# A change to a kernel

A Trainium2 kernel in Tile. Each change is traced through the code before it is run; then its result is given, and at the end why.

## The inputs

From the reference program:

~~~python
D_MODEL = 1024
BATCH = 1
SEQ = 256
DEPTH = 2
GRID_W = 64
CTX_LEN = 256
EPS = 1e-6
F32 = jnp.float32
D_MIX = D_MODEL
N_MIXERS = 4
D_GROUP = D_MIX // N_MIXERS
HY_ORDER = 2
HY_HEADS = 4
HY_SHORT = 3
HY_EMB = 33
HY_BANDS = (HY_EMB - 1) // 2
HY_FFN = 64
HY_TARGET = 1e-2
HY_FAST_PCT = 0.3
HY_SLOW_PCT = 1.5
GM_CHUNK = 128
GM_HEADS = 4
CV_WIDTH = 31
CV_GROUPS = 4
MLA_HEADS = 4
MLA_NOPE = 64
MLA_ROPE = 32
MLA_V = 64
MLA_Q_RANK = 192
MLA_KV_RANK = 128
ROPE_BASE = 10000.0
ATTN_BLOCK = 128
N_EXPERTS = 16
N_EXPERT_GROUPS = 4
EXPERTS_PER_GROUP = N_EXPERTS // N_EXPERT_GROUPS
TOP_K = 2
GROUP_SCORE_TOPK = 2
D_EXPERT = 512
HY_COLS = (HY_ORDER + 1) * D_GROUP
GM_COLS = 2 * D_GROUP
CV_COLS = 2 * D_GROUP
MQ_COLS = MLA_Q_RANK
MKV_COLS = MLA_KV_RANK + MLA_ROPE
HY_OFF = 0
GM_OFF = HY_OFF + HY_COLS
CV_OFF = GM_OFF + GM_COLS
MQ_OFF = CV_OFF + CV_COLS
MKV_OFF = MQ_OFF + MQ_COLS
IN_COLS = MKV_OFF + MKV_COLS
kernel_name = "hybrid_hymba_flow_block"
~~~

The reference program's inputs, by name, type and shape:

~~~text
x: float32 [1, 256, 1024]
c: float32 [1, 1024]
ctx: float32 [1, 256, 1024]
c_ctx: float32 [1024]
ada_w: float32 [2, 1024, 6144]
ada_b: float32 [2, 6144]
norm1_g: float32 [2, 1024]
norm2_g: float32 [2, 1024]
w_in: float32 [2, 1024, 2144]
hy_short_w: float32 [2, 3, 768]
hy_short_b: float32 [2, 768]
hy_f_w1: float32 [2, 33, 64]
hy_f_b1: float32 [2, 64]
hy_f_freq: float32 [2, 64]
hy_f_w2: float32 [2, 64, 64]
hy_f_b2: float32 [2, 64]
hy_f_w3: float32 [2, 64, 1024]
hy_bias: float32 [2, 2, 256]
gm_ln_g: float32 [2, 256]
gm_ln_b: float32 [2, 256]
gm_ws: float32 [2, 4, 128, 128]
gm_bs: float32 [2, 4, 128]
cv_dw_w: float32 [2, 31, 256]
cv_dw_b: float32 [2, 256]
cv_ln_g: float32 [2, 256]
cv_ln_b: float32 [2, 256]
mla_qa_norm: float32 [2, 192]
w_uq: float32 [2, 192, 384]
mla_kva_norm: float32 [2, 128]
w_ukv: float32 [2, 128, 512]
mix_norm_g: float32 [2, 1024]
w_out: float32 [2, 1024, 1024]
w_router: float32 [1024, 16]
router_bias: float32 [16]
exp_w_gate: float32 [2, 16, 1024, 512]
exp_w_up: float32 [2, 16, 1024, 512]
exp_w_down: float32 [2, 16, 512, 1024]
final_norm_g: float32 [1024]
~~~

## The kernel

This version passes the check below. Parts that the changes do not touch are left out, as marked.

~~~python
import math
from contextlib import ExitStack
import numpy as np
import concourse.bass as bass
import concourse.tile as tile
from concourse import mybir
from concourse._compat import with_exitstack
F32 = mybir.dt.float32
F32R = mybir.dt.float32r
I32 = mybir.dt.int32
AF = mybir.ActivationFunctionType
OP = mybir.AluOpType
AX = mybir.AxisListType
ET = mybir.EngineType
PSUM = bass.MemoryType.PSUM
DRAM = bass.MemoryType.DRAM
D = 1024
L = 256
NE = 16
EPS = 1e-6
CH = 2048
RING = 2
ARING = 3
WIDE, WIDER = (3, 3), (4, 4)
BANKS = {"tp": 1, "md": 1, "pj": 2, "sc": 2, "ob": 2}
ORDER = (0, 1, 6, 7, 4, 5, 2, 3)
MANUAL = {ET.PE}
SLOTS = (24, 24)
BLK = 64
QSCALE = 1.0 / math.sqrt(96.0)
TWO_PI_HI = 6.28125
TWO_PI_LO = 2.0 * math.pi - 6.28125
MAGIC = 12582912.0
PI_IN = 3.1415925
T_CONST, T_CONST2 = 9.0, 17.0
T_X = (14.3, 15.8, 22.0, 23.5)
T_ADA = (7.5, 13.0, 20.5, 26.0, 29.0, 32.0, 38.0, 41.0)
def _offsets(parts):
    at, out = 0, {}
    for name, n in parts:
        out[name] = (at, n)
        at += n
    return out, at
CONST, NCONST = _offsets([
# ... lines 45 to 48 left out
NFIRST, NLATE = CONST["df"][0], CONST["upper"][0]
FCONST, NFCONST = _offsets([("kx0", 256), ("ki0", 256), ("dec", 512)])
PAR, NPAR = _offsets([
# ... lines 52 to 55 left out
FPAR, NFPAR = _offsets([("fq", 1), ("b1", 1), ("b2", 1), ("w1", 64), ("w2", 64), ("pad", 125), ("zt", 256),
                        ("w3", 1024)])
MISC, NMISC = _offsets([("ct", 256), ("n1g", 16), ("n2g", 16), ("adab", 192), ("wr", 256), ("rb", 16)])
PIECES = ["ckv", "mix", "cq0", "cva0", "cvb0", "hv0", "hv1", "hx0", "hx1", "cva1", "cvb1", "hx2", "hx3",
          "gmu0", "gmu1", "gv0", "gv1"]
class Loom:
    def __init__(self):
        self.t, self.tasks, self.events, self.spent = 0.0, [], {}, 0.0
    def add(self, gen, rank):
        self.tasks.append([rank, len(self.tasks), gen, self.t, None])
    def fire(self, name, delay=0.0):
        self.events[name] = self.t + self.spent + delay
# ... lines 68 to 96 left out
def hybrid_block_kernel(ctx: ExitStack, tc: tile.TileContext, xin, const, fconst, par, fpar, misc, fng,
                        ada, win, wout, exps, out, dump=None, upto=99):
    nc = tc.nc
    P = 128
    kc = ctx.enter_context(tc.tile_pool(name="kc", bufs=1))
    ring = ctx.enter_context(tc.tile_pool(name="ring", bufs=1))
    psp = ctx.enter_context(tc.tile_pool(name="psp", bufs=1, space=PSUM))
    drp = ctx.enter_context(tc.tile_pool(name="drp", bufs=1, space=DRAM))
    def right(name, bufs=1):
        return tc.tile_pool(name=name, bufs=bufs, side="right")
    def bank(tag="tp"):
        return psp.tile([P, 512], F32, name="b_" + tag, tag=tag, bufs=BANKS[tag])
    class Ring:
        def __init__(self, pool, size, tag):
            self.pool, self.size, self.tag, self.users = pool, size, tag, []
    class Stream:
        def __init__(self, *rings):
            self.rings = list(rings)
            self.plan, self.held = [], {}
            self.emitted = self.taken = self.done_ = 0
        def pump(self, most=1 << 30):
            while self.emitted < len(self.plan) and most:
# ... lines 119 to 129 left out
                w = r.pool.tile([P, CH], F32, name="w", tag=r.tag, bufs=r.size)
# ... lines 131 to 134 left out
        def take(self, *spec):
            assert self.plan[self.taken] == spec, (self.plan[self.taken], spec)
            self.taken += 1
            return self.held.pop(self.taken - 1)
        def done(self, n=1):
            self.done_ += n
            self.pump()
    def source(kind, l, a):
        if kind == "ada":
            return ada[l * 24 + a]
        if kind == "win":
            return win[l, :, a * CH:min((a + 1) * CH, 17 * D)]
        if kind == "wout":
            return wout[l * 4 + a]
        return exps[l * NE * 6 + a]
# ... lines 150 to 158 left out
    def mm(out_, lhsT, rhs, **kw):
        n = 1
        for d in rhs.shape[1:]:
            n *= d
        cols = lhsT.shape[1]
        tiles = (4 if cols <= 32 else 2 if cols <= 64 else 1) if "tile_position" in kw else 1
        if lhsT.dtype == F32:
            loom.spent += max(n * 4 / 2400.0, 0.21) / tiles
        else:
            loom.spent += max(n / 2400.0, 0.06)
        nc.tensor.matmul(out_, lhsT=lhsT, rhs=rhs, **kw)
    def transpose(out_, in_, idn):
        loom.spent += 0.215
        nc.tensor.transpose(out_, in_, idn)
    def open_wide(name, size, mods_too=True):
        main.rings.append(Ring(ctx_wide.enter_context(tc.tile_pool(name=name, bufs=size)), size, "w"))
        if mods_too:
            main.rings.append(Ring(ring, ARING, "m"))
        main.pump()
    def close_wide():
        del main.rings[1:]
        ctx_wide.close()
    ctx_wide = ExitStack()
    cst = kc.tile([P, NCONST], F32, name="cst")
    msc = kc.tile([P, NMISC], F32, name="msc")
    def C(name, a=0, b=None):
        at, n = CONST[name]
        return cst[:, at + a:at + (n if b is None else b)]
    def MS(name, a=0, b=None):
        at, n = MISC[name]
        return msc[:, at + a:at + (n if b is None else b)]
    ident = C("ident")
    ones = C("ones")
    mT = [kc.tile([P, 6, 8, 2], F32, name=f"mT{l}") for l in range(2)]
    half = kc.tile([P, 1], F32, name="half")
    nc.gpsimd.memset(half, -0.5)
    def inv_sqrt(pool, src, n, tag):
        r = pool.tile([P] + list(src.shape[1:]), F32, name=tag)
        nc.vector.tensor_scalar(r, src, 1.0 / n, EPS, op0=OP.mult, op1=OP.add)
        nc.gpsimd.tensor_tensor(r, r, half.to_broadcast(list(r.shape)) if len(r.shape) == 2 else
                                half[:, None, :].to_broadcast(list(r.shape)), op=OP.pow)
        return r
    rr = {"n": 0}
    def copy(dst, src):
        rr["n"] += 1
        if rr["n"] % 2:
            nc.scalar.activation(dst, src, AF.Copy)
        else:
            nc.vector.tensor_copy(dst, src)
    rowp = ctx.enter_context(tc.tile_pool(name="rowp", bufs=2))
    rp = ctx.enter_context(tc.tile_pool(name="rp", bufs=1))
    def mod_cols(l, a):
# ... lines 211 to 218 left out
        r = rowp.tile([P, L], F32, name="rows")
# ... lines 220 to 224 left out
        at = l * 96 + a * 4
        nc.vector.tensor_tensor(mT[l][:, v, 2 * i:2 * i + 2].rearrange("p q c -> p (q c)"), b[:, :4],
                                MS("adab", at, at + 4), op=OP.add)
    def mod_first():
        for a, t in zip(ada_first, T_ADA):
            yield ("at", t)
            yield from mod_cols(0, a)
            loom.fire(f"mod{a}", 0.5)
    def mod_rest():
        yield "h"
        for l, cols in ((0, ada_rest), (1, ada_first + ada_rest)):
            for a in cols:
                yield from mod_cols(l, a)
                yield 2.5
    def bcast(v, h, c):
        b = bank("ob")
        for q in range(4):
            nc.tensor.matmul(b[:, q * P:(q + 1) * P], lhsT=v[:, 4 * h + q, c:c + 1].to_broadcast([P, P]), rhs=ident,
                             start=True, stop=True)
        return b
    hbuf = drp.tile([512, D], F32, name="hbuf")
    ybuf = drp.tile([1024, D], F32, name="ybuf")
    kbuf = drp.tile([P, 5, 512], F32, name="kbuf")
# ... lines 248 to 251 left out
        def sine(src, b0):
            a = slot("sna")
            n = a[:64, L:]
            a = a[:64, :L]
            nc.vector.tensor_scalar(a, src, fs[:64, b0:b0 + 1], fs[:64, 0:1], op0=OP.add, op1=OP.mult)
            nc.vector.tensor_scalar(n, a, 1.0 / (2.0 * math.pi), MAGIC, op0=OP.mult, op1=OP.add)
            nc.vector.tensor_scalar(n, n, -MAGIC, None, op0=OP.add)
            nc.vector.scalar_tensor_tensor(a, n, -TWO_PI_HI, a, op0=OP.mult, op1=OP.add)
            nc.vector.scalar_tensor_tensor(a, n, -TWO_PI_LO, a, op0=OP.mult, op1=OP.add)
            nc.vector.tensor_scalar(a, a, PI_IN, -PI_IN, op0=OP.min, op1=OP.max)
            nc.scalar.activation(n, a, AF.Sin)
            return n
# ... lines 264 to 308 left out
        def spectrum(i, mat, src):
            b = bank("sc")
            for tt in range(2):
                mm(b, lhsT=mat(tt), rhs=src[tt].rearrange("p o c -> p (o c)"), start=(tt == 0), stop=(tt == 1))
            nc.vector.tensor_mul(KS[i], b, rn)
# ... lines 314 to 327 left out
    def mix(l):
        T = 4 if l == 0 else 2
        N = T * P
        S = N // L
        with ExitStack() as mctx:
# ... lines 333 to 338 left out
            def slot(name):
                return sl.tile([P, 512], F32, name=name, tag="sl")
            def seg(ap, w=L):
                return ap.rearrange("p (s t) -> p s t", t=w)
            pr = pp.tile([P, NPAR], F32, name="pr")
            def R(name, a=0, b=None):
                at, n = PAR[name]
                return pr[:, at + a:at + (n if b is None else b)]
            KS = [pp.tile([P, 512], F32, name=f"KS{i}") for i in range(5)]
            xs = []
            loom.events.clear()
            if l == 0:
                for t in range(4):
                    xres[t] = xp.tile([P, D], F32, name=f"x{t}")
                fs = [slot("fs") for _ in range(2)]
                w3 = [wp.tile([P, D], F32, name="w3", tag="wh") for _ in range(2)]
                fc = wp.tile([P, D], F32, name="fc", tag="wl")
# ... lines 356 to 380 left out
                def late_loads():
                    yield ("at", 33.0)
                    zero = slot("zero")
                    nc.gpsimd.memset(zero, 0.0)
                    nc.gpsimd.dma_start(ybuf.rearrange("(p r) (a d) -> p (r a) d", p=P, d=512),
                                        zero[:, None, :].to_broadcast([P, 16, 512]))
                    main.pump()
                    nc.sync.dma_start(pr, par[l])
                    nc.sync.dma_start(cst[:, NLATE:], const[:, NLATE:])
# ... lines 390 to 395 left out
            hh = hp.tile([P, 8, 512], F32R, name="hh", tag="hh")
            hl = hp.tile([P, 8, 512], F32R, name="hl", tag="hl")
            def norm():
                ss = sm.tile([P, 4, 2], F32, name="ss", bufs=1)
                for t in range(4):
# ... lines 401 to 405 left out
                    s1 = sm.tile([P, 1], F32, name="s1")
# ... lines 407 to 417 left out
                aT = sm.tile([P, 8, 2], F32, name="aT", bufs=1)
# ... lines 419 to 453 left out
            def split(src, n=D):
                wh = wp.tile([P, D], F32R, name="wh", tag="wh")
                wl = wp.tile([P, D], F32R, name="wl", tag="wl")
                nc.scalar.activation(wh[:, :n], src, AF.Copy)
                nc.gpsimd.tensor_tensor(wl[:, :n], src, wh[:, :n].bitcast(F32), op=OP.subtract)
                return wh, wl
            def mm3(dst, lhs, rhs, first, last, shared=False):
                for i, (a, b_) in enumerate(((0, 0), (1, 0), (0, 1))):
                    mm(dst, lhsT=lhs[a], rhs=rhs[b_], start=first and i == 0, stop=last and i == 2,
                       skip_group_check=shared)
# ... lines 464 to 482 left out
            def tok_bcast(r, g, width):
                b = bank()
                for t in range(width // P):
                    mm(b[:, t * P:(t + 1) * P], lhsT=r[:, g, t:t + 1].to_broadcast([P, P]), rhs=ident,
                       start=True, stop=True)
                return b
# ... lines 489 to 494 left out
            def into(t_, n):
                def f(b):
                    nc.scalar.activation(t_[:, :n], b[:, :n], AF.Copy)
                return f
            def short(i):
                def f(b):
                    zt = slot("zc")
                    z = seg(zt[:, :N])
                    p = seg(b[:, :N])
                    nc.scalar.activation(z, p, AF.Identity, bias=R("hsb", i, i + 1),
                                         scale=R("hsw", i * 3 + 1, i * 3 + 2))
                    nc.vector.scalar_tensor_tensor(z[:, :, 1:], p[:, :, :L - 1], R("hsw", i * 3, i * 3 + 1),
                                                   z[:, :, 1:], op0=OP.mult, op1=OP.add)
                    nc.vector.scalar_tensor_tensor(z[:, :, :L - 1], p[:, :, 1:], R("hsw", i * 3 + 2, i * 3 + 3),
                                                   z[:, :, :L - 1], op0=OP.mult, op1=OP.add)
                    zc[i] = zt
                return f
            def gate_a(i):
                def f(b):
                    gl = sm.tile([P, S, L + 30], F32, name="gl", bufs=2)
                    nc.gpsimd.memset(gl[:, :, 0:15], 0.0)
                    nc.gpsimd.memset(gl[:, :, L + 15:L + 30], 0.0)
                    nc.scalar.activation(gl[:, :, 15:L + 15], seg(b[:, :N]), AF.Copy)
                    gates[i] = gl
                return f
            def gate_b(i):
                def f(b):
                    sg = slot("sg")
                    nc.scalar.activation(sg[:, :N], b[:, :N], AF.Sigmoid)
                    gl = gates[i]
                    nc.gpsimd.tensor_tensor(gl[:, :, 15:L + 15], gl[:, :, 15:L + 15], seg(sg[:, :N]), op=OP.mult)
                    act_ = slot("cacc")
                    ac = seg(act_[:, :N])
                    nc.vector.tensor_scalar(ac, gl[:, :, 0:L], R("cvw", i * 31, i * 31 + 1), R("cvb", i, i + 1),
                                            op0=OP.mult, op1=OP.add)
                    cacc[i] = act_
                    gates[i] = ac, gl
                    loom.fire(f"gate{i}", 2.0)
                return f
            def taps(i):
                yield f"gate{i}"
                ac, gl = gates[i]
                for j in range(1, 31):
                    nc.vector.scalar_tensor_tensor(ac, gl[:, :, j:j + L], R("cvw", i * 31 + j, i * 31 + j + 1),
                                                   ac, op0=OP.mult, op1=OP.add)
                    if j % 2 == 0:
                        yield 2.0 if l == 0 else 1.2
                loom.fire(f"cvb{i}", 1.0)
            def gelu_u(i):
                def f(b):
                    g = slot("gu")
                    nc.scalar.activation(g[:, :N], b[:, :N], AF.Gelu_apprx_tanh)
                    gu[i] = g
                return f
# ... lines 549 to 556 left out
            def products():
                yield "h"
                w = None
                for j, name in enumerate(PIECES):
# ... lines 561 to 576 left out
                    else:
                        kh = int(name[2])
                        if not kh:
                            vb.extend(bank("pj") for _ in range(T // 2))
                        for t in range(T):
                            ts_ = slice(t * P, (t + 1) * P)
                            for k in range(4):
                                ks = slice(k * L, (k + 1) * L)
                                kk = 4 * kh + k
                                mm3(vb[t // 2][:, (t % 2) * L:(t % 2 + 1) * L], (hh[:, kk, ts_], hl[:, kk, ts_]),
                                    (wh[:, ks], wl[:, ks]), kk == 0 and t % 2 == 0, kk == 7 and t % 2 == 1, True)
                            if t == 1:
                                yield 0.0
# ... lines 590 to 593 left out
            def attention():
# ... lines 595 to 630 left out
                def qproj(m, n):
                    b = bank()
                    mm(b[:, :n], lhsT=R("uq", m * P, (m + 1) * P), rhs=cq0[:, :n], start=True, stop=False)
                    mm(b[:, :n], lhsT=R("uq", 512 + m * P, 512 + (m + 1) * P)[:64], rhs=mixs[:64, :n],
                       start=False, stop=True)
                    return b
# ... lines 637 to 651 left out
                yield 1.5
                ob = [bank("ob") for _ in range(2)]
                def unit(s, h, qt):
                    k0 = s * L
                    nk = 512 - k0
                    q0 = s * L + qt * P
                    b = bank("sc")
                    o_ = 64 * (h % 2)
                    mm(b[:, :nk], lhsT=qn[h // 2][o_:o_ + 64, q0:q0 + P], rhs=kn[h // 2][o_:o_ + 64, k0:],
# ... lines 661 to 663 left out
                    mx = sm.tile([P, 3], F32, name="mx", bufs=6)
# ... lines 665 to 678 left out
                    for k in range(nk // P):
                        kk = k0 // P + k
                        mm(ob[h // 2][64 * (h % 2):64 * (h % 2) + 64, q0:q0 + P],
                           lhsT=va[kk // 2][:, (kk % 2) * L + h * 64:(kk % 2) * L + (h + 1) * 64],
                           rhs=pT[:, k * P:(k + 1) * P], start=(k == 0), stop=(k == nk // P - 1),
# ... lines 684 to 686 left out
                while jobs or live:
                    if jobs and len(live) < 2:
                        live.append([unit(*jobs.pop(0)), loom.t])
                    live.sort(key=lambda x: x[1])
                    u = live[0]
                    if u[1] > loom.t:
                        yield u[1] - loom.t
                        continue
                    try:
                        d = next(u[0])
# ... lines 697 to 701 left out
                for i in range(2):
                    y = slot("ya")
                    copy(y[:, :N], ob[i][:, :N])
                    ya.append(y)
                yield 1.0
                yield from group(3, ya)
            cur = []
            def hyena():
# ... lines 710 to 712 left out
                for o in range(2):
# ... lines 714 to 724 left out
                    Y = {}
                    def KB(i):
                        return KS[i][:, o * L:(o + 1) * L][:, None, :].to_broadcast([P, S, L])
                    for m in range(2):
                        U = []
                        for f in (m, 2 + m):
                            b = bank("sc")
                            for tt in range(2):
                                mm(b[:, :N], lhsT=C("df", tt * 512 + f * P, tt * 512 + (f + 1) * P),
# ... lines 734 to 749 left out
                    for i in range(2):
                        b = bank("sc")
                        for s in range(S):
                            for j, m in enumerate((0, 2, 1, 3)):
# ... lines 754 to 762 left out
            def conv_out(i):
# ... lines 764 to 785 left out
                yield 1.5
                loom.fire(f"cv{i}")
            def conv_norm():
                yield "cv0"
                yield "cv1"
                yield from group(2, [cacc[0], cacc[1]])
            def spatial():
                yield "gv1"
                vn = []
                for m in range(T // 2):
                    v2 = slot("vn")
                    nc.scalar.activation(v2, vb[m], AF.Gelu_apprx_tanh)
                    for t in range(2):
                        v = v2[:, t * L:(t + 1) * L]
                        st = sm.tile([P, 6], F32, name="st")
                        nc.vector.bn_stats(st, v)
                        mv = sm.tile([P, 2], F32, name="mv")
                        nc.vector.bn_aggr(mv, st)
                        r = inv_sqrt(sm, mv[:, 1:2], 1.0, "rv")
                        nc.vector.tensor_scalar(v, v, mv[:, 0:1], r, op0=OP.subtract, op1=OP.mult)
# ... lines 806 to 823 left out
            def group(g, ys):
                r = yield from tok_inv([[(y, P, N) for y in ys]], L, "ry")
                b = tok_bcast(r, 0, N)
                for i in range(2):
                    if dump is not None:
                        dump(f"raw{l}_{g}_{i}", ys[i][:, :N])
                    y = slot("y32")
                    nc.vector.scalar_tensor_tensor(y[:, :N], ys[i][:, :N], R("mixg", 2 * g + i, 2 * g + i + 1), b[:, :N],
                                                   op0=OP.mult, op1=OP.mult)
                    ys32[2 * g + i] = y
                yield 1.5
            loom.add(norm(), 0)
            if upto > 1:
# ... lines 837 to 845 left out
                loom.add(products(), 8)
            with tc.manual_schedule(engines=MANUAL):
                loom.run("h")
            with tc.manual_schedule(engines={ET.PE}):
                loom.run()
            if upto <= 1:
                vctx.close()
                return
            yh = hp.tile([P, 8, 512], F32R, name="yh", tag="hh")
            yl = hp.tile([P, 8, 512], F32R, name="yl", tag="hl")
# ... lines 856 to 861 left out
            if l:
                hp2 = ctx_wide.enter_context(tc.tile_pool(name="hx", bufs=1))
                hx = [hp2.tile([P, T, D], F32R, name=n) for n in ("hxh", "hxl")]
            open_wide(f"wide{l}", WIDE[l])
            with tc.manual_schedule(engines={ET.PE}):
                return project(l, T, S, yh, yl, split, mm3, hx)
    def project(l, T, S, yh, yl, split, mm3, hx):
        N = T * P
        V = nc.vector
        with ExitStack() as pctx:
            sb = pctx.enter_context(right(f"sb{l}"))
            ar = sb.tile([P, 8, 2], F32, name="ar")
# ... lines 874 to 877 left out
            wra = sb.tile([P, S, 8, 32], F32, name="wra")
            sw = sb.tile([P, S, 16], F32, name="sw")
# ... lines 880 to 886 left out
            a2, s2 = [[sb.tile([P, D], F32, name=f"{n}{c}") for c in range(S)] for n in ("a2", "s2")]
            ssq = sb.tile([P, T, 4], F32, name="ssq")
            lg = bank("md")
            def after(q, bs_, g1):
                qs = slice(q * L, (q + 1) * L)
                for t in range(T):
                    o = sb.tile([P, L], F32, name="o", bufs=3)
                    V.tensor_mul(o, bs_[t // 2][:, (t % 2) * L:(t % 2 + 1) * L], g1[:, t // 2])
                    (nc.gpsimd if t % 2 else V).tensor_tensor(xres[t][:, qs], xres[t][:, qs], o, op=OP.add)
                    nc.scalar.activation(sb.tile([P, L], F32, name="junk", bufs=2), xres[t][:, qs], AF.Square,
                                         accum_out=ssq[:, t, q:q + 1])
                for j in range(2):
                    k = 2 * q + j
                    b = bank("ob")
                    for t in range(T):
                        nc.tensor.transpose(b[:, t * P:(t + 1) * P], xres[t][:, k * P:(k + 1) * P], ident)
                    hk = sb.tile([P, N], F32, name="hk", bufs=2)
                    copy(hk, b[:, :N])
                    g = 32 * (k % 4)
                    for c in range(S):
                        cs = slice(c * L, (c + 1) * L)
                        nc.tensor.matmul(lg[g:g + 32, cs], lhsT=wra[:, c, k, :], rhs=hk[:, cs],
                                         start=(k < 4 and c == 0), stop=(k >= 4 and c == S - 1), tile_position=(0, g),
                                         skip_group_check=True)
            late = None
            for q in range(4):
                w = main.take("wout", l, q)
                bs_ = [bank(("pj", "sc")[q % 2]) for _ in range(T // 2)]
                g1 = sb.tile([P, S, L], F32, name="g1", bufs=2)
                b = bank()
# ... lines 917 to 923 left out
                for j, kk in enumerate(ORDER):
                    wh, wl = pieces[kk // 4]
                    ks = slice((kk % 4) * L, (kk % 4 + 1) * L)
                    for t in range(T):
                        ts_ = slice(t * P, (t + 1) * P)
                        mm3(bs_[t // 2][:, (t % 2) * L:(t % 2 + 1) * L], (yh[:, kk, ts_], yl[:, kk, ts_]),
                            (wh[:, ks], wl[:, ks]), j == 0 and t % 2 == 0, j == 7 and t % 2 == 1, True)
                main.done()
                if late:
# ... lines 933 to 938 left out
            after(*late)
            if dump is not None:
                for t in range(T):
                    dump(f"xmid{l}_{t}", xres[t])
            def rt(name, *shape):
                return rp.tile([P, 4] + list(shape), F32, name=name, tag=name)[:, :T]
# ... lines 945 to 947 left out
            lgs = sb.tile([P, N], F32, name="lgs")
            V.tensor_copy(lgs, lg[:, :N])
            b = bank()
            for t in range(T):
                nc.tensor.matmul(b[:, t * 16:(t + 1) * 16], lhsT=lgs[:, t * P:(t + 1) * P], rhs=C("stk"),
                                 start=True, stop=True)
            sc = rt("sc", 16)
            for t in range(T):
                V.scalar_tensor_tensor(sc[:, t], b[:, t * 16:(t + 1) * 16], r2[:, t:t + 1], sw[:, t // 2],
                                       op0=OP.mult, op1=OP.add)
            nc.scalar.activation(sc, sc, AF.Sigmoid)
            for t in range(T):
                h = sb.tile([P, D], F32, name="hf", bufs=2)
# ... lines 961 to 966 left out
                else:
                    nc.scalar.dma_start(hbuf[t * P:(t + 1) * P, :], h)
                if dump is not None:
                    dump(f"hf{l}_{t}", h)
            sel = rt("sel", 16)
            V.tensor_tensor(sel, sc, MS("rb")[:, None, :].to_broadcast([P, T, 16]), op=OP.add)
            s4 = sel.rearrange("p t (g e) -> p t g e", e=4)
            m1, n1, m2, n2_, gs = rt("m1", 4), rt("n1", 4), rt("m2", 4), rt("n2", 4), rt("gs", 4)
# ... lines 975 to 984 left out
            def first_max(dst, vals, weights, n):
                V.tensor_reduce(red, vals, axis=AX.X, op=OP.max)
                V.tensor_tensor(dst, vals, red.to_broadcast([P, T, n]), op=OP.is_equal)
                V.tensor_tensor(dst, dst, weights[:, None, :].to_broadcast([P, T, n]), op=OP.mult)
                V.tensor_reduce(red, dst, axis=AX.X, op=OP.max)
                V.tensor_tensor(dst, dst, red.to_broadcast([P, T, n]), op=OP.is_equal)
# ... lines 991 to 993 left out
            V.tensor_tensor(s4, s4, mg[:, :, :, None].to_broadcast([P, T, 4, 4]), op=OP.add)
            oh = [rt("oh1", 16), rt("oh2", 16)]
            first_max(oh[0], sel, C("we"), 16)
            V.scalar_tensor_tensor(sel, oh[0], -1e30, sel, op0=OP.mult, op1=OP.add)
            first_max(oh[1], sel, C("we"), 16)
            M = rt("M", 16)
# ... lines 1000 to 1003 left out
            for d in range(1, T):
                nc.tensor.matmul(b[:, d * 16:T * 16], lhsT=ones, rhs=Mf[:, :(T - d) * 16], start=False,
                                 stop=(d == T - 1))
            b2 = bank("ob")
            for t in range(T):
                nc.tensor.matmul(b2[:, :16], lhsT=ones, rhs=M[:, t], start=(t == 0), stop=(t == T - 1))
            pos = rt("pos", 16)
            V.tensor_copy(pos.rearrange("p t e -> p (t e)"), b[:, :T * 16])
            cnt = rp.tile([P, 16], I32, name="cnt", tag="cnt")
            V.tensor_copy(cnt, b2[:, :16])
            tmp = rt("tmp", 16)
            pk = rt("pk", 2)
            rk = []
            tid = C("tid")[:, :T]
            idx = rp.tile([P, 48], I32, name="idx", tag="idx")
# ... lines 1019 to 1025 left out
            if l == 0:
                b = bank()
                for t in range(T):
                    for k in range(2):
                        q = sb.tile([P, P], F32, name="q1h", bufs=3)
                        V.tensor_scalar(q, C("iota"), pk[:, t, k:k + 1], None, op0=OP.is_equal)
                        nc.tensor.matmul(b[:, :32], lhsT=q, rhs=rk[k][:, t, :2].rearrange("p a e -> p (a e)"),
                                         start=(t == 0 and k == 0), stop=(t == T - 1 and k == 1))
                to_index(idx[:, :32], b[:, :32], P, 32, sb)
                V.tensor_copy(idx[:BLK, 32:], idx[BLK:, 16:32])
            gw = rt("gw", 2)
            for k in range(2):
                V.tensor_tensor(tmp, oh[k], sc, op=OP.mult)
                V.tensor_reduce(gw[:, :, k:k + 1], tmp, axis=AX.X, op=OP.add)
            V.tensor_tensor(red, gw[:, :, 0:1], gw[:, :, 1:2], op=OP.add)
# ... lines 1041 to 1044 left out
            gc = rp.tile([P, 2, 16], F32, name="gc", tag="gc")
            b = bank()
            for m in range(2):
                for t in range(T):
                    for k in range(2):
                        q = sb.tile([P, P], F32, name="q1h", bufs=3)
                        V.tensor_scalar(q, C("iota2", m * P, (m + 1) * P), pk[:, t, k:k + 1], None, op0=OP.is_equal)
                        nc.tensor.matmul(b[:, m * 16:(m + 1) * 16], lhsT=q, rhs=rk[k][:, t, 2],
                                         start=(t == 0 and k == 0), stop=(t == T - 1 and k == 1))
            V.tensor_copy(gc.rearrange("p m e -> p (m e)"), b[:, :32])
            pd = rt("pd", 16)
            V.tensor_scalar(pd, M, 1.0, 1e6, op0=OP.subtract, op1=OP.mult)
            V.tensor_tensor(pd, pd, pos, op=OP.add)
            V.tensor_tensor(pos, oh[0], oh[1], op=OP.add)
            if dump is not None:
                dump(f"sc{l}", sc.rearrange("p t e -> p (t e)"))
                dump(f"gw{l}", gw.rearrange("p t e -> p (t e)"))
                dump(f"M{l}", Mf)
        return dict(cnt=cnt, idx=idx, gc=gc, pd=pd, pk=pk, rk=rk, hx=hx)
    def to_index(dst, src, n, w, pool):
        e = pool.tile([P, w], F32, name="ixe")
        nc.vector.tensor_scalar(e[:n], src, 0.0, 1e6, op0=OP.is_equal, op1=OP.mult)
        nc.vector.scalar_tensor_tensor(dst, src, -1.0, e[:n], op0=OP.add, op1=OP.add)
    sT = kc.tile([P, 8, 32], F32, name="sT")
    xp = ctx.enter_context(tc.tile_pool(name="xp", bufs=1))
    def moe(l, cnt, idx, gc, pd, pk, rk, hx):
        T = 4 if l == 0 else 2
        N = T * P
        S = N // L
        V = nc.vector
        with ExitStack() as mctx:
            ep = mctx.enter_context(right(f"ep{l}"))
            ew = mctx.enter_context(right(f"ew{l}", 2))
            if l == 0:
                G = [ep.tile([P, D], F32, name=f"G{i}") for i in range(4)]
                Y = [ep.tile([BLK, D], F32, name=f"Y{i}") for i in range(3)]
                for g in G:
                    nc.gpsimd.memset(g, 0.0)
            def gather(e):
                nc.gpsimd.indirect_dma_start(out=G[e % 3], out_offset=None, in_=hbuf[:, :],
                                             in_offset=bass.IndirectOffsetOnAxis(ap=idx[:, e:e + 1], axis=0),
                                             bounds_check=N - 1, oob_is_err=False)
            if l == 0:
# ... lines 1088 to 1090 left out
            if l == 0:
                g2 = [ep.tile([P, D], F32, name=f"g2{c}") for c in range(S)]
# ... lines 1093 to 1095 left out
            else:
                g2f = ep.tile([P, 512], F32, name="g2f")
                b = bank("ob")
                for h in range(2):
                    for q in range(4):
# ... lines 1101 to 1104 left out
            def onehot(e, cols):
                qs = []
                for t in range(T):
                    q = ew.tile([P, P], F32R if l else F32, name=f"oh{t}", tag=f"oh{t}")
                    V.tensor_scalar(q, cols, pd[:, t, e:e + 1], None, op0=OP.is_equal)
                    qs.append(q)
                return qs
            def to_slots(h, b):
                copy(h.rearrange("p k s -> p (k s)"), b)
            def fetch(oh, tag="hE"):
                h = ew.tile([P, 8, BLK], F32, name=tag, tag=tag, bufs=2 if tag == "hE" else 1)
                b = bank("ob")
                for k in range(8):
                    for t in range(T):
                        for i in range(2):
                            nc.tensor.matmul(b[:, k * BLK:(k + 1) * BLK], lhsT=hx[i][:, t, k * P:(k + 1) * P],
                                             rhs=oh[t][:, :BLK], start=(t == 0 and i == 0),
                                             stop=(t == T - 1 and i == 1))
                to_slots(h, b)
                return h
            def turn(g, s0, n, tag="hE"):
                h = ew.tile([P, 8, n], F32, name=tag, tag=tag, bufs=2 if tag == "hE" else 1)
                step = 512 // n
                for j in range(0, 8, step):
                    b = bank("ob")
                    for k in range(step):
                        nc.tensor.transpose(b[:, k * n:(k + 1) * n], g[s0:s0 + n, (j + k) * P:(j + k + 1) * P],
                                            ident[s0:s0 + n, s0:s0 + n])
                    to_slots(h[:, j:j + step], b)
                return h
            def mm_in(w, h, s0=0):
                b = bank("pj")
                for k in range(8):
                    for j in range(2):
                        at = (k % 2) * D + j * 512
                        nc.tensor.matmul(b[64 * j:64 * j + 64], lhsT=h[:, k, s0:s0 + BLK],
                                         rhs=w[k // 2][:, at:at + 512],
                                         start=(k == 0), stop=(k == 7), tile_position=(0, 64 * j))
                return b
            def act(b, gate):
                sg = ew.tile([P, 512], F32, name="sgl", tag="sgl")
                nc.scalar.activation(sg[64:], b[:64], AF.Silu)
                a = ew.tile([P, 512], F32, name="am", tag="am")
                V.scalar_tensor_tensor(a[64:], sg[64:], gate[64:], b[64:], op0=OP.mult, op1=OP.mult)
                return a
            def mm_out(w, a, between=None):
                b = bank()
                for f in range(4):
                    nc.tensor.transpose(b[:, f * 64:(f + 1) * 64], a[64:, f * P:(f + 1) * P], ident[64:, 64:])
                aT = ew.tile([P, 4, 64], F32, name="aTe", tag="aTe")
                copy(aT.rearrange("p f s -> p (f s)"), b[:, :256])
                if between:
                    between()
                b = bank("sc")
                for f in range(4):
                    for j in range(2):
                        at = (f % 2) * D + j * 512
                        nc.tensor.matmul(b[64 * j:64 * j + 64], lhsT=aT[:, f, :], rhs=w[4 + f // 2][:, at:at + 512],
                                         start=(f == 0), stop=(f == 3), tile_position=(0, 64 * j))
                return b
            def rows(b, y):
                nc.scalar.activation(y[:, :512], b[:64], AF.Copy)
                V.tensor_copy(y[:, 512:], b[64:])
            def scatter(y, ix):
                nc.gpsimd.indirect_dma_start(out=ybuf[:2 * N, :],
                                             out_offset=bass.IndirectOffsetOnAxis(ap=ix, axis=0),
                                             in_=y, in_offset=None, bounds_check=2 * N - 1, oob_is_err=False)
            def spread(oh, tag="ohT"):
                tag = tag if l else "ohT"
                b = bank("md")
                for t in range(T):
                    nc.tensor.transpose(b[:, t * P:(t + 1) * P], oh[t].bitcast(F32), ident)
                o = ew.tile([P, N], F32R, name=tag, tag=tag, bufs=1 if l == 0 or tag == "ohT1" else 3)
                nc.scalar.activation(o, b[:, :N], AF.Copy)
                return o
            def parts(b, tag="go"):
                yf = ew.tile([P, 512], F32, name="yf", tag="am")
                if l:
                    V.tensor_mul(yf, b, g2f)
                else:
                    V.tensor_copy(yf, b)
                st = ew.tile([P, D], F32R, name="st", tag=tag, bufs=1 if tag == "go" else 2)
                for h in range(2):
                    a, o = slice(64 * h, 64 * h + 64), slice(64 - 64 * h, 128 - 64 * h)
                    cs = slice(h * 512, (h + 1) * 512)
                    nc.scalar.activation(st[a, cs], yf[a], AF.Copy)
                    V.tensor_tensor(st[o, cs], yf[a], st[a, cs].bitcast(F32), op=OP.subtract)
                return st
            def add(st, ohT):
                for h in range(2):
                    cs = slice(h * 512, (h + 1) * 512)
                    for t in range(T):
                        b = bank("ob")
                        nc.tensor.matmul(b, lhsT=ohT[:, t * P:(t + 1) * P], rhs=st[:, cs], start=True, stop=True)
                        if l:
                            V.tensor_tensor(xres[t][:, cs], b, xres[t][:, cs], op=OP.add)
                        else:
                            o = ew.tile([P, 512], F32, name="go2", tag="sgl")
                            V.tensor_mul(o, b, g2[t // 2][:, cs])
                            nc.gpsimd.tensor_tensor(xres[t][:, cs], xres[t][:, cs], o, op=OP.add)
            def overflow(e, w, cv, local):
                off = ew.tile([P, 1], F32, name="off", tag="off")
                V.memset(off, float(P))
                with tc.For_i(P, cv, BLK):
                    cols = ew.tile([P, P], F32, name="cols", tag="cols", bufs=1)
                    V.tensor_scalar(cols, C("iota2", 0, P), off, None, op0=OP.add)
                    b = bank()
                    for t in range(T):
                        for k in range(2):
                            q = ew.tile([P, P], F32, name="q1h", tag="q1h")
                            V.tensor_scalar(q, cols, pk[:, t, k:k + 1], None, op0=OP.is_equal)
                            nc.tensor.matmul(b[:, :3], lhsT=q, rhs=rk[k][:, t, :, e],
                                             start=(t == 0 and k == 0), stop=(t == T - 1 and k == 1))
                    gate = ew.tile([P, 1], F32, name="gate", tag="gate")
                    V.tensor_copy(gate, b[:, 2:3])
                    if local:
                        oh = onehot(e, cols)
                        ohT = spread(oh, "ohT1")
                    if l:
                        h = fetch(oh, "hO")
                    else:
                        ix = ew.tile([BLK, 2], I32, name="ixo", tag="ixo")
                        to_index(ix, b[:BLK, :2], BLK, 2, ew)
                        g = ew.tile([BLK, D], F32, name="go", tag="go", bufs=1)
                        nc.gpsimd.memset(g, 0.0)
                        nc.gpsimd.indirect_dma_start(out=g, out_offset=None, in_=hbuf[:, :],
                                                     in_offset=bass.IndirectOffsetOnAxis(ap=ix[:, 0:1], axis=0),
                                                     bounds_check=N - 1, oob_is_err=False)
                        h = turn(g, 0, BLK, "hO")
                    b = mm_out(w, act(mm_in(w, h), gate))
                    if local:
                        add(parts(b), ohT)
                    else:
                        yo = ew.tile([BLK, D], F32, name="yo", tag="go", bufs=1)
                        rows(b, yo)
                        scatter(yo, ix[:, 1:2])
                    V.tensor_scalar(off, off, float(BLK), None, op0=OP.add)
            def collect():
                for t in range(T):
                    ys = [G[(2 * t + k) % 4] for k in range(2)]
                    for k in range(2):
                        nc.sync.dma_start(ys[k], ybuf[k * N + t * P:k * N + (t + 1) * P, :])
                    V.tensor_add(ys[0], ys[0], ys[1])
                    V.tensor_mul(ys[0], ys[0], g2[t // 2])
                    V.tensor_add(xres[t], xres[t], ys[0])
            def hot(e):
                return onehot(e, C("iota2", 0, P)) if l or e == NE - 1 else None
            def prep(e, oh):
                return (fetch(oh) if l else turn(G[e % 3], 0, P)), spread(oh) if oh else None
            ready = prep(0, hot(0))
            owed = None
            for e in range(NE):
                local = l or e == NE - 1
                if l == 0 and e + 2 < NE:
                    gather(e + 2)
                w = [main.take("exp", l, 6 * e + q) for q in range(6)]
                hE, ohT = ready
                b = mm_in(w, hE)
                oh = hot(e + 1) if e + 1 < NE else None
                a = act(b, gc[:, 0, e:e + 1])
                if owed:
                    add(*owed)
                def between():
                    nonlocal ready
                    if e + 1 < NE:
                        ready = prep(e + 1, oh)
                b = mm_out(w, a, between)
                if local:
                    if l == 0:
                        collect()
                    owed = parts(b, "st" if l else "go"), ohT
                else:
                    rows(b, Y[e % 2])
                    scatter(Y[e % 2], idx[:BLK, 16 + e:17 + e])
                if e == NE - 1:
                    add(*owed)
                engs = [ET.PE, ET.DVE, ET.Activation, ET.Pool, ET.SP]
                cv = nc.values_load(cnt[0:1, e:e + 1], engines=engs, min_val=0, max_val=N)
                with tc.If(cv > BLK):
                    if local:
                        oh1 = onehot(e, C("iota2", P, 2 * P))
                        ohT = spread(oh1, "ohT1")
                    h, s0 = (fetch(oh1, "hO"), 0) if l else (hE, BLK)
                    b = mm_out(w, act(mm_in(w, h, s0), gc[:, 1, e:e + 1]))
                    if local:
                        add(parts(b), ohT)
                    else:
                        rows(b, Y[2])
                        scatter(Y[2], idx[:BLK, 32 + e:33 + e])
                    with tc.If(cv > P):
                        overflow(e, w, cv, local)
                main.done(6)
            if dump is not None:
                for t in range(T):
                    dump(f"x{l}_{t}", xres[t])
    routed = mix(0)
    if upto > 2:
        moe(0, **routed)
        close_wide()
    if upto > 3:
        routed = mix(1)
    if upto > 4:
        moe(1, **routed)
    if upto <= 4:
        ctx_wide.close()
        return
    close_wide()
    with tc.tile_pool(name="fin", bufs=2) as fp:
        fg = fp.tile([P, D], F32, name="fg", bufs=1)
        nc.scalar.dma_start(fg, bass.AP(tensor=fng.tensor, offset=fng.offset, ap=[[0, P], [1, D]]))
        ss = fp.tile([P, 2], F32, name="ssf", bufs=1)
        for t in range(2):
            o = fp.tile([P, D], F32, name="of")
# ... lines 1318 to 1321 left out
def _constants():
    c = np.zeros((128, NCONST), np.float32)
    fc = np.zeros((128, NFCONST), np.float32)
    def put(name, a):
        a = np.asarray(a)
        dst, (at, n) = (c, CONST[name]) if name in CONST else (fc, FCONST[name])
        dst[:a.shape[0], at:at + n] = a.reshape(a.shape[0], -1)
# ... lines 1329 to 1358 left out
    put("cosq", np.tile(cq, (4, 1)))
    put("sinq", np.tile(sq, (4, 1)))
# ... lines 1361 to 1372 left out
    put("iota", np.tile(np.arange(128), (128, 1)))
    put("iota2", np.tile(np.arange(128) % 64, (128, 2)) + 64 * (np.arange(256) >= 128))
# ... lines 1375 to 1378 left out
    put("wg", np.tile(4 - np.arange(4), (128, 1)))
    put("we", np.tile(16 - np.arange(16), (128, 1)))
    return c, fc, zt
def _pack(i):
# ... lines 1383 to 1388 left out
    for l in range(2):
        def put(name, v):
            at, n = PAR[name]
            par[l, :v.shape[0], at:at + n] = v.reshape(v.shape[0], -1)
        def cols(v):
            return v.reshape(-1, 128).T
# ... lines 1395 to 1401 left out
        at = PAR["qa"][0]
# ... lines 1403 to 1408 left out
        put("glg", np.tile(f["gm_ln_g"][l], (128, 1)))
        put("glb", np.tile(f["gm_ln_b"][l], (128, 1)))
# ... lines 1411 to 1414 left out
        at = PAR["uq"][0]
# ... lines 1416 to 1433 left out
    def putm(name, v):
        at, n = MISC[name]
        misc[:, at:at + n] = v.reshape(128, -1)
    putm("ct", ct)
    putm("wr", wr)
    putm("rb", np.tile(f["router_bias"], (128, 1)))
# ... lines 1440 to 1452 left out
    def tiles(v):
        return v.reshape(2, 8, 128, -1, 128).transpose(0, 2, 3, 1, 4).reshape(2, 128, -1)
    gv = w[:, :, 1024:1280].reshape(2, 8, 128, 256).transpose(0, 2, 1, 3).reshape(2, 128, 2048)
    a["win"] = np.ascontiguousarray(np.concatenate([tiles(ordered), gv], axis=2))
    a["wout"] = np.ascontiguousarray(
        f["w_out"].reshape(2, 8, 128, 4, L).transpose(0, 3, 2, 1, 4)).reshape(8, 128, CH)
    ex = np.empty((2, NE, 6, 128, 2, D), np.float32)
    for n, at in (("exp_w_gate", 0), ("exp_w_up", 512)):
        ex[:, :, :4, :, :, at:at + 512] = f[n].reshape(2, NE, 4, 2, 128, 512).transpose(0, 1, 2, 4, 3, 5)
    ex[:, :, 4:] = f["exp_w_down"].reshape(2, NE, 2, 2, 128, D).transpose(0, 1, 2, 4, 3, 5)
    a["exps"] = ex.reshape(2 * NE * 6, 128, CH)
    return {k: np.ascontiguousarray(v, dtype=np.float32) if v.dtype != np.float32 else np.ascontiguousarray(v)
            for k, v in a.items()}
_INS = ["xin", "const", "fconst", "par", "fpar", "misc", "fng", "ada", "win", "wout", "exps"]
def kernel(**inputs):
# ... lines 1468 to 1474 left out
    for name in _INS:
        v = packed[name]
        arrays[f"in_{name}_dram"] = v
        args.append(nc.dram_tensor(f"in_{name}_dram", v.shape, _mybir.dt.from_np(v.dtype), kind="ExternalInput").ap())
    args.append(nc.dram_tensor("out_0_dram", (1, L, D), F32, kind="ExternalOutput").ap())
# ... lines 1480 to 1484 left out
~~~

## The check

Each version is built for the chip and then run in the instruction-level simulator with its race detector on. The run must end, and the outputs must be finite and agree with the reference within bounds. A version can fail by a data race, a semaphore race, a deadlock, NaN or inf, wrong values, a read of memory that it has not written, or a refusal by the build. The simulator fills memory that was never written with NaN and refuses most reads of bytes that still belong to an earlier tile. Tile gives a tile its slot at its first write; tiles of one tag take their slots in the order in which the code first writes them, while other ready work may be reordered; a deadlock over slots is found when the kernel is built.

## Change 1, to the kernel above

~~~diff
--- before.py
+++ after.py
@@ -1147,7 +1147,7 @@
                 a = ew.tile([P, 512], F32, name="am", tag="am")
                 V.scalar_tensor_tensor(a[64:], sg[64:], gate[64:], b[64:], op0=OP.mult, op1=OP.mult)
                 return a
-            def mm_out(w, a, between=None):
+            def mm_out(w, a, between=None, tag="ob"):
                 b = bank()
                 for f in range(4):
                     nc.tensor.transpose(b[:, f * 64:(f + 1) * 64], a[64:, f * P:(f + 1) * P], ident[64:, 64:])
@@ -1155,7 +1155,7 @@
                 copy(aT.rearrange("p f s -> p (f s)"), b[:, :256])
                 if between:
                     between()
-                b = bank("sc")
+                b = bank(tag)
                 for f in range(4):
                     for j in range(2):
                         at = (f % 2) * D + j * 512
@@ -1257,6 +1257,8 @@
                 local = l or e == NE - 1
                 if l == 0 and e + 2 < NE:
                     gather(e + 2)
+                engs = [ET.PE, ET.DVE, ET.Activation, ET.Pool, ET.SP]
+                cv = nc.values_load(cnt[0:1, e:e + 1], engines=engs, min_val=0, max_val=N)
                 w = [main.take("exp", l, 6 * e + q) for q in range(6)]
                 hE, ohT = ready
                 b = mm_in(w, hE)
@@ -1268,32 +1270,29 @@
                     nonlocal ready
                     if e + 1 < NE:
                         ready = prep(e + 1, oh)
-                b = mm_out(w, a, between)
-                if local:
-                    if l == 0:
-                        collect()
-                    owed = parts(b, "st" if l else "go"), ohT
-                else:
-                    rows(b, Y[e % 2])
-                    scatter(Y[e % 2], idx[:BLK, 16 + e:17 + e])
-                if e == NE - 1:
-                    add(*owed)
-                engs = [ET.PE, ET.DVE, ET.Activation, ET.Pool, ET.SP]
-                cv = nc.values_load(cnt[0:1, e:e + 1], engines=engs, min_val=0, max_val=N)
+                first = mm_out(w, a, between, "sc")
                 with tc.If(cv > BLK):
                     if local:
                         oh1 = onehot(e, C("iota2", P, 2 * P))
-                        ohT = spread(oh1, "ohT1")
+                        ohT1 = spread(oh1, "ohT1")
                     h, s0 = (fetch(oh1, "hO"), 0) if l else (hE, BLK)
                     b = mm_out(w, act(mm_in(w, h, s0), gc[:, 1, e:e + 1]))
                     if local:
-                        add(parts(b), ohT)
+                        add(parts(b), ohT1)
                     else:
                         rows(b, Y[2])
                         scatter(Y[2], idx[:BLK, 32 + e:33 + e])
                     with tc.If(cv > P):
                         overflow(e, w, cv, local)
                 main.done(6)
+                if not local:
+                    rows(first, Y[e % 2])
+                    scatter(Y[e % 2], idx[:BLK, 16 + e:17 + e])
+                    continue
+                if l == 0:
+                    collect()
+                owed = parts(first, "st" if l else "go"), ohT
+            add(*owed)
             if dump is not None:
                 for t in range(T):
                     dump(f"x{l}_{t}", xres[t])
~~~

### Trace

**Step 1. Hunks, in order.**
- `mm_out` gains `tag="ob"`. Its second bank becomes `bank(tag)` in place of `bank("sc")`, so calls that pass no tag move from tag "sc" (2 banks) to tag "ob" (2 banks).
- `engs` and `cv = nc.values_load(...)` move from after the main block to the top of each trip. They read `cnt[0:1, e:e+1]`.
- The main call becomes `first = mm_out(w, a, between, "sc")`. The `parts`/`rows`/`scatter`/`collect` code in front of the `If` goes away, as does `if e == NE - 1: add(*owed)`.
- Inside the `If`, the spread result is named `ohT1` instead of rebinding `ohT`.
- After `main.done(6)` come `rows(first, ...)`, `scatter` and `continue`, or else `collect` and `owed = parts(first, ...), ohT`. `add(*owed)` now follows the loop.

**Step 2. The earlier register load.** Is `cnt` written before the load? `V.tensor_copy(cnt, b2[:, :16])` is in `project`, which returns before `moe` starts. The tile has tag "cnt" in `rp`, and `e` runs 0..15 inside its 16 columns. `cv` is used only by `If(cv > BLK)`, `If(cv > P)` and `overflow` of the same trip. Nothing changes in value.

**Step 3. PSUM banks.** `first` holds one of two "sc" banks across the `If`.
- Who takes "sc" inside the `If`? `mm_in` uses "pj", `spread` uses "md", the transposes in `mm_out` and the column matmul in `overflow` use "tp", and `fetch`, `turn`, `add` and now `mm_out` use "ob". So "sc" is untouched there.
- On "ob": in the `If` for l = 1, `fetch` takes one bank and `to_slots` drains it. Then `mm_out` takes one and `parts(b)` drains it, before `add` takes its four in turn (2 halves × T = 2). Each bank's reader is written before the next-but-one allocation, so two suffice.
- In the next trip, `first` takes the other "sc" bank, and the old one has been read by `rows` or `parts`.

The skill's bank-collision rule concerns simultaneous access by two engines. Distinct live tiles occupy distinct banks here, and Tile orders the accesses within a tile.

**Step 4. The `owed` bookkeeping.**
- l = 1, e = 0: `owed` is None. At the trip's end it becomes (st0, ohT0).
- e = 1: `add(*owed)` adds expert 0 after `act`, then `owed` becomes expert 1.
- e = 15: adds expert 14, then `owed` becomes expert 15, and the `add` after the loop uses it. All sixteen are added once.
- l = 0: e = 0..14 take `continue` with `owed` still None. At e = 15 it is set, and added after the loop.

The values are right on paper, provided that the tiles survive.

**Step 5. Which tiles now live across the `If`?** They include `first` (step 3), and `ohT`, whose last reader moved. Formerly, at e = 15, `owed` was added before the `If`. Now `ohT` is read by `nc.tensor.matmul(b, lhsT=ohT[:, t * P:(t + 1) * P], ...)` in an `add` after it. Where does `ohT` sit, and what else asks for that slot?

`spread` says:
`tag = tag if l else "ohT"`
`o = ew.tile([P, N], F32R, name=tag, tag=tag, bufs=1 if l == 0 or tag == "ohT1" else 3)`

For l = 1, "ohT" has 3 slots and "ohT1" has 1. At trip e, ohT_e and ohT_{e+1} are live and ohT_{e-1} has been released by `add(*owed)` before `between` runs. That is two of three, and the `If` uses the separate "ohT1" slot. No clash arises there.

For l = 0 the requested tag is discarded: both calls use "ohT" with a single slot.

**Step 6. l = 0 by hand.**
- e = 0..13: `hot(e+1)` returns None, so `spread` is not called. `local` is False, so the `If` does not spread either.
- e = 14: `oh = hot(15)` gives four one-hots. `between` runs `prep(15, oh)`, and `spread(oh)` writes ohT into the one slot. `local` is False, so this trip's `If` and `overflow` make no spread.
- e = 15: `local` is True and `hE, ohT = ready`. `first` is computed. The `If` is always traced, whatever `cv` holds at run time, and runs `ohT1 = spread(oh1, "ohT1")`. With l = 0 that is a second tile of tag "ohT", bufs = 1. Its first write is `nc.scalar.activation(o, b[:, :N], AF.Copy)`.

That write needs ohT's slot to be released. The release follows ohT's last reader, which is the `add(*owed)` after the loop.

**Step 7. Could the final `add` be scheduled ahead of the `If` and free the slot?** Its st comes from `parts(first, "go")`, and for l = 0 tag "go" also has one slot (`bufs=1 if tag == "go"`). The `parts(b)` inside the `If` takes that tag first in code order, so the later "go" tile must wait for the `If`'s `add(parts(b), ohT1)`. Moreover, the final `add` accumulates into `xres[t][:, cs]`, which the `add` inside the `If` also updates, and `collect()` writes `xres[t]` between them. Those dependencies put the final `add` after the `If`. An `If` is scheduled as one unit, so it cannot be split around the `add`.

The cycle is therefore: the `If` waits for ohT's slot, the slot waits for the final `add`, and the final `add` waits for the `If`. In the version before, `if e == NE - 1: add(*owed)` stood in front of the `If` and released the slot in time.

**Step 8. Remaining places.**
- "am": `a` of the main pass is consumed by the transposes inside `mm_out`. `parts` takes yf later with two slots in rotation, so no tile is kept across.
- `hE` in the `If` for l = 0 is read with `s0 = BLK`. "hE" has 2 slots, and only prep(e+1) comes between, as before.
- `Y[e % 2]` and `Y[2]` are distinct tiles. Their scatter indices come from different `idx` columns, so moving the first scatter behind the second changes no row's value.
- `collect` still follows the scatters of all fifteen non-local trips in code.
- `main.done(6)` ahead of `rows(first, ...)` releases only weights, all read already by then. The body of `pump` is partly left out, and nothing here depends on it.

**Step 9. Weighing.** Banks, register load, accumulation order and l = 1 slots close. The l = 0 trip e = 15 does not: two tiles of tag "ohT" overlap in life with one slot, and the release of the first depends on work ordered after the second. This holds on every schedule and independently of the routing counts, because the `If` body is traced anyway. The forecast is a slot deadlock found while the kernel is built.

Verdict before the run: it deadlocks (chance of passing: 4 in 100).

### Result

The version deadlocked.

~~~text
DeadlockException: Deadlock detected!
Tile w_7570 (needed by I-7571, InstDMACopy from kernel.py::132) is waiting for a slot of tag 'w' (without tag= or offset=, a tile's tag is its name) of pool 'ring' (bufs=2); all of that tag's slots are held by w_7003, w_7005.
Tile ohT_7320 (needed by I-7306, BassTileConditionalBlock from kernel.py::1274) is waiting for a slot of tag 'ohT' (without tag= or offset=, a tile's tag is its name) of pool 'ew0' (bufs=1); all of that tag's slots are held by ohT_7088.
Tile w_9936 (needed by I-9937, InstDMACopy from kernel.py::132) is waiting for a slot of tag 'm' of pool 'ring' (bufs=3); all of that tag's slots are held by w_9161, w_9163, w_9165.
If the tiles on a line above must be live at the same time, raise bufs= for their tag or give some of them another tag.
  line 1479, in kernel: with _tile.TileContext(nc) as tc:
~~~

## Trying a fix

Steps 5 to 7 found it: ohT_7320, needed by the `If` of line 1274, wants the single "ohT" slot of 'ew0' that ohT_7088 holds for the closing `add`. The repair must free that slot beforehand; rebuilding layer 0's `ohT` after the `If` adds no SBUF slot.

~~~diff
--- before.py
+++ after.py
@@ -1249,5 +1249,5 @@
                     V.tensor_add(xres[t], xres[t], ys[0])
             def hot(e):
-                return onehot(e, C("iota2", 0, P)) if l or e == NE - 1 else None
+                return onehot(e, C("iota2", 0, P)) if l else None
             def prep(e, oh):
                 return (fetch(oh) if l else turn(G[e % 3], 0, P)), spread(oh) if oh else None
@@ -1292,4 +1292,5 @@
                 if l == 0:
                     collect()
+                    ohT = spread(onehot(e, C("iota2", 0, P)))
                 owed = parts(first, "st" if l else "go"), ohT
             add(*owed)
~~~

No layer 0 "ohT" tile now lives across the `If`: expert 15's is made after it from `pd` and "iota2", which are still unchanged, so its values are the same. Every one-hot and the "md" bank have their readers before the next request, and layer 1 is untouched. No tag gains a slot. The remaining risk is a fault hidden by the build failure, for instance around `first`, which stays in "sc" across the conditional, or the early register load. Chance of passing: 87 in 100.

The patched version passed the check.

The run confirms that layer 0 builds and agrees with the reference when expert 15's `ohT` is made after the `If`; the patched version was not run on a chip. The patch cures the fault for the check and keeps the change. It gives up making that `ohT` ahead of the block, in trip 14. Another place is `spread`: a slot of its own for "ohT1" in layer 0, untried; its 2048 bytes per partition would first have to be freed elsewhere, since the pools open there already take about 212,000 bytes of about 208 KiB. With it, and with room made for it in SBUF, the first tile could keep its slot across the block, so it was too strict to say that the repair must free that slot beforehand.

## Why change 1 failed

The rule comes from the code. `spread` discards the requested tag in layer 0 (`tag = tag if l else "ohT"`) and gives "ohT" one slot, so no such tile may be live across a block that spreads another.

In the kernel before the change, `if e == NE - 1: add(*owed)` stood ahead of the `If` and ended the first tile's life there.

On a chip. The build stops while the instructions are being ordered, so no program exists and nothing reaches a chip.

The trace in hindsight. Steps 5 to 7 decided it, and they hold. Step 7 rests on dependencies that the scheduler cannot drop: `xres`, `collect()` and the one-slot "go" tile.

`overflow`, inside the same block, requests a further "ohT" tile in layer 0. The patched version covers it too, because the tile read by the final `add` is first written after the whole block.

The patched version keeps the "sc" bank of `first`, the early register load and the `owed` handling of steps 2 to 4. Its passing run supports them together, not one by one.

To carry over. When a consumer is moved from before a conditional block to after it, look up the real tag and `bufs` of every tile it reads, for each layer, and check that the block does not need more slots of such a tag than the tiles live across it leave free; with one slot it may need none. A different tag argument at the call proves nothing if the helper overrides it.
